# A change to a kernel

A Trainium2 kernel in Tile. Each change is traced through the code before it is run; then its result is given, and at the end why.

## The inputs

From the reference program:

~~~python
D_MODEL = 1024
BATCH = 1
SEQ = 256
DEPTH = 2
DEC_BATCH = 8
DEC_SEQ = 16
PAST_LEN = 256
CHUNK = 64
Q_BLOCK = 128
MLA_HEADS = 8
MLA_NOPE = 64
MLA_ROPE = 32
MLA_V = 64
MLA_Q_RANK = 384
MLA_KV_RANK = 256
ROPE_BASE = 10000.0
MLA_SCALE = (MLA_NOPE + MLA_ROPE) ** -0.5
GDN_HEADS = 4
GDN_DK = 64
GDN_DV = 64
GDN_CONV = 4
QKV_DIM = 2 * GDN_HEADS * GDN_DK + GDN_HEADS * GDN_DV
CONV_CH = 256
CONV_WIDTH = 31
D_MIX = MLA_HEADS * MLA_V + GDN_HEADS * GDN_DV + CONV_CH
D_FF = ((8 * D_MODEL // 3 + 255) // 256) * 256
DN_ALPHA = (2 * DEPTH) ** 0.25
DN_BETA = (8 * DEPTH) ** -0.25
IN_SIZES = (MLA_Q_RANK, MLA_KV_RANK, MLA_ROPE, QKV_DIM, GDN_HEADS, GDN_HEADS, GDN_HEADS * GDN_DV, 2 * CONV_CH)
D_IN = sum(IN_SIZES)
IN_SPLITS = tuple(int(s) for s in np.cumsum(IN_SIZES)[:-1])
kernel_name = 'hybrid_streaming_encoder_step'
~~~

## The kernel

This version passes the check below. Parts that the changes do not touch are left out, as marked.

~~~python
import math
from contextlib import ExitStack, contextmanager
import numpy as np
import concourse.bass as bass
import concourse.tile as tile
from concourse import mybir
from concourse._compat import with_exitstack
F32 = mybir.dt.float32
F32R = mybir.dt.float32r
BF16 = mybir.dt.bfloat16
I32 = mybir.dt.int32
AF = mybir.ActivationFunctionType
OP = mybir.AluOpType
AX = mybir.AxisListType
D = 1024
ALPHA = 4 ** 0.25
SCALE = 96 ** -0.5
DFF = 2816
NEG = -1.0e30
C_CQ, C_CKV, C_QKV, C_BAZ, C_GLU, C_GATE = 0, 384, 672, 1440, 1704, 1960
K_ID, K_ONE, K_BLK = 0, 128, 256
K_UT, K_SL, K_UTC, K_MN = 384, 640, 896, 1024
K_M4, K_L1, K_IND, K_PAR, K_HD, K_MH = 1152, 1156, 1220, 1230, 1232, 1234
K_COS, K_SIN, K_KP = 1236, 1332, 1428
K_CF, K_SF = 1429, 1701
K_T16 = 1973
K_N = 2101
# ... lines 28 to 35 left out
        same = p[:, None] // n == p[None, :] // n
# ... lines 37 to 63 left out
PRI = {
    'ffn': -28, 'cpost': -118, 'cq': -397, 'q2': 33, 'gdn': 425, 'uvo': -233, 'kv0': 238, 'gsam': -326, 'gk': 27,
    'cv1': 94, 'sat': -1046, 'ckv': -10, 'gso': -45, 'pat': 4, 'glu': -115, 'kvb': 308, 'taps': -7, 'inw': 415,
    'go': -194, 'gs2': -365, 'kvk': 181, 'puk': 226, 'glv': 128, 'go2': -19, 'pat7': -365, 'gf': 5, 'pat5': 49,
    'cpq1': 83, 'pat4': -720, 'cpost2': -147, 'cpost0': -812, 'sat0': -348, 'qkv2': -34, 'pat1': -288, 'ftx': -72,
    'ftx2': -156, 'gs3': 25, 'taps5': -37, 'go0': -766, 'q1': 92, 'pat0': -70, 'inw1': 437, 'qkv3': 75, 'cpost1': 19,
    'kbg': -206, 'gdn2': 190, 'inv': 192, 'taps3': 82, 'dec': -8, 'taps0': -393, 'gtx0': 1, 'cvo': 199, 'cpq0': -1449,
    'sat6': 345, 'gdn1': -21, 'cpq3': 4, 'go1': 211, 'pat6': -768, 'inw2': 175, 'cpq': 6, 'gtx3': 267, 'kpa': -93,
    'gtx2': -185, 'mat3': 9, 'ftx1': -6,
}
ENG = {
    'par': 's', 'yst': 's', 'kpp': 'a', 'kt2': 'a', 'rcq': 'd', 'pk': 'p', 'rck': 'd', 'Ps': 'a', 'qpe': 'p',
    'ckr': 'a', 'cwr': 'a', 'pkl': 's', 'qpm': 'p', 'ogd': 's', 'hst': 's', 'gw': 'a', 'cqn': 'a', 'uvr': 's',
    'zz': 'd', 'acc': 'd', 'xld': 'p', 'cqg': 'a', 'ogc': 's', 'scr': 'a', 'okv': 'a', 'gac': 'd', 'kn': 'd',
    'oL': 'd', 'scr2': 's', 'cbh': 'p', 'rln': 'p', 'cy': 'd', 'qc0': 'a', 'qc1': 'd', 'U': 'a', 'qpn': 'a',
    'rrr': 'p',
}
@with_exitstack
def encoder_step(ctx, tc, I, O):
    nc = tc.nc
    depth = I['w_in'].shape[0]
    mm = nc.tensor.matmul
    act, dve, pool, sp = nc.scalar, nc.vector, nc.gpsimd, nc.sync
    cst = ctx.enter_context(tc.tile_pool(name="cst", bufs=1))
    par = ctx.enter_context(tc.tile_pool(name="par", bufs=1))
    xtp = ctx.enter_context(tc.tile_pool(name="xtp", bufs=1))
    stm = ctx.enter_context(tc.tile_pool(name="stm", bufs=3))
    smp = ctx.enter_context(tc.tile_pool(name="smp", bufs=1))
    psp = ctx.enter_context(tc.tile_pool(name="psp", bufs=1, space=bass.MemoryType.PSUM))
    drp = ctx.enter_context(tc.tile_pool(name="drp", bufs=2, space=bass.MemoryType.DRAM))
    BANKS = {"g": 3, "G": 3, "K": 2}
    SMALL = {"Gs": 21, "Ks": 14, "Ms": 4, "Ls": 6}
    turn = [0, 0]
    NW = 3
    TAIL = 2
    def psum(name, tag):
        return psp.tile([128, 512], F32, name=name, tag=tag, bufs=BANKS[tag])
    def psum2(name):
        turn[0] += 1
        tags = "gKgKg"
        return psum(name, tags[turn[0] % len(tags)])
    def psum3(name):
        turn[1] += 1
        tags = "G"
        return psum(name, tags[turn[1] % len(tags)])
    def small(n, tag, name="s"):
        assert n <= 32
        return smp.tile([128, n], F32, name=name, tag=tag, bufs=SMALL[tag])
    def dram(src, off, ap):
        return bass.AP(tensor=src.tensor, offset=src.offset + off, ap=ap)
    def copy(o, i):
        act.activation(o, i, AF.Copy)
    def tt(o, a, b, op):
        dve.tensor_tensor(o, a, b, op=op)
    def stt(o, a, s, b, op0, op1):
        dve.scalar_tensor_tensor(o, a, s, b, op0=op0, op1=op1)
    def ts(o, a, s0, s1, op0, op1=None):
        if op1 is None:
            dve.tensor_scalar(o, a, s0, None, op0=op0)
        else:
            dve.tensor_scalar(o, a, s0, s1, op0=op0, op1=op1)
    def cp(site, o, i, d='a'):
        e = ENG.get(site, d)
        if e == 'a':
            act.activation(o, i, AF.Copy)
        else:
            (dve if e == 'd' else pool).tensor_copy(o, i)
    def scl(site, o, i, s, d='a'):
        if ENG.get(site, d) == 'a':
            act.activation(o, i, AF.Copy, scale=s)
        else:
            ts(o, i, s, None, OP.mult)
    def dq(site, d='p'):
        return {'p': pool, 's': sp, 'a': act}[ENG.get(site, d)]
    shift = [0]
    def at(name, i=''):
        sub = name + str(i)
        off = PRI.get(name, 0)
        if i != '':
            off += PRI.get(sub, 0)
        tc.cur_priority += off - shift[0]
        shift[0] = off
    def split(h, l, src):
        copy(h, src)
        tt(l, src, h.bitcast(F32), OP.subtract)
    def g3(out, lh, ll, rh, rl, first, last):
        mm(out, lh, rh, start=first, stop=False)
        mm(out, lh, rl, start=False, stop=False)
        mm(out, ll, rh, start=False, stop=last)
    ctab = cst.tile([128, K_N], F32, name="ctab")
# ... lines 154 to 156 left out
    identb = cst.tile([128, 128], BF16, name="identb")
    dve.tensor_copy(identb, ident)
    mnb = cst.tile([128, 128], BF16, name="mnb")
    def tr(out, in_, k=128):
        nc.tensor.transpose(out, in_, ident[:k, :k])
    def rpow(site, o, i, y, w):
        if ENG.get(site, 'p') == 'p':
            pool.tensor_tensor(o, i, mhalf.to_broadcast(list(i.shape)), op=OP.pow)
            return
        ts(y.bitcast(I32), i.bitcast(I32), 1, None, OP.logical_shift_right)
        ts(y.bitcast(I32), y.bitcast(I32), -1, 0x5f3759df, OP.mult, OP.add)
        for k in range(3):
            tt(w, y, y, OP.mult)
            stt(w, w, -0.5, i, OP.mult, OP.mult)
            stt(o if k == 2 else y, w, 1.5, y, OP.add, OP.mult)
    xsrc = [I['x_prompt'][0, 0:128, :], I['x_prompt'][0, 128:256, :], I['x_sample'].rearrange("b t d -> (b t) d")]
    def new_T(name):
        return (xtp.tile([128, 8, 384], F32R, name=name + "h", tag="Th"),
                xtp.tile([128, 8, 384], F32R, name=name + "l", tag="Tl"))
    def transpose_x(x, t, T, tags="KK"):
        for q in range(2):
            p = psum("pxT", tags[q])
            for k in range(4):
                tr(p[:, k * 128:(k + 1) * 128], x[:, t, (4 * q + k) * 128:(4 * q + k + 1) * 128])
            sl = (slice(None), slice(4 * q, 4 * q + 4), slice(t * 128, t * 128 + 128))
            split(T[0][sl], T[1][sl], p.rearrange("p (k c) -> p k c", k=4))
    def w_raw(src, nk, n):
        raw = stm.tile([128, 1024], F32, name="raw", tag="raw", bufs=2)
        v = raw[:, :nk * n].rearrange("p (k n) -> p k n", k=nk)
        sp.dma_start(v, src)
        return v
    def w_slots():
        return (stm.tile([128, 1024], F32R, name="whi", tag="whi", bufs=NW), stm.tile([128, 1024], F32R, name="wlo", tag="wlo", bufs=NW))
    def w_chunk(src, nk, n, slots=None):
        raw = w_raw(src, nk, n)
        hi, lo = (a[:, :nk * n].rearrange("p (k n) -> p k n", k=nk) for a in slots or w_slots())
        if nk > 1:
            for k in range(nk):
                split(hi[:, k], lo[:, k], raw[:, k])
        else:
            for c in (slice(0, n // 2), slice(n // 2, n)):
                split(hi[:, :, c], lo[:, :, c], raw[:, :, c])
        return hi, lo
    def w_pair(w, c0):
        wr = w.rearrange("(k p) c -> p k c", p=128)
        ch = [[a.rearrange("p (k n) -> p k n", k=8) for a in w_slots()] for _ in range(2)]
        for j in range(2):
            raw = w_raw(wr[:, 4 * j:4 * j + 4, c0:c0 + 256], 4, 256)
            for m in range(2):
                split(ch[m][0][:, 4 * j:4 * j + 4, :], ch[m][1][:, 4 * j:4 * j + 4, :],
                      raw[:, :, m * 128:m * 128 + 128])
        return ch
    def feat(ch, T, tags, staged=False):
        outs = [psum("pf", tag) for tag in tags]
        for r in ((slice(0, 256), slice(256, 384)) if staged else (slice(0, 384),)):
            for o, (h, l) in zip(outs, ch):
                for k in range(8):
                    g3(o[:, r], h[:, k, :], l[:, k, :], T[0][:, k, r], T[1][:, k, r], k == 0, k == 7)
        return outs
    def tok_major(w, c0, n, T, evac, tags="ggg"):
        wr = w.rearrange("(k p) c -> p k c", p=128)
        kk = 1024 // n
        ps = [psum("pt", tag) for tag in tags]
        for k0 in range(0, 8, kk):
            nk = min(kk, 8 - k0)
            h, l = w_chunk(wr[:, k0:k0 + nk, c0:c0 + n], nk, n)
            for t in range(3):
                for k in range(k0, k0 + nk):
                    sl = (slice(None), k, slice(t * 128, t * 128 + 128))
                    g3(ps[t][:, :n], T[0][sl], T[1][sl], h[:, k - k0, :], l[:, k - k0, :], k == 0, k == 7)
        for t in range(3):
            evac(t, ps[t])
# ... lines 229 to 245 left out
    def one_k(p, e, lhs, t, n, hfs=(0, 1)):
        j, k, h, l = e
        sl = (slice(None), k, slice(t * 128, t * 128 + 128))
        for hf in hfs:
            c = slice(hf * 512, hf * 512 + 512)
            g3(p[hf], lhs[0][sl], lhs[1][sl], h[:, 0, c], l[:, 0, c], j == 0, j == n - 1)
# ... lines 252 to 274 left out
    def bcast_load(dst, src, n, site='lnp'):
        dq(site, 's').dma_start(dst, dram(src, 0, [[0, 128], [1, n]]))
    xT = new_T("xT")
    with tc.tile_pool(name="x0", bufs=1, side="right", reuse_waits="tile") as x0p:
        x = x0p.tile([128, 3, D], F32, name="x0")
# ... lines 280 to 283 left out
    for L in range(depth):
        left, gl_, ge_, k2_, k3_, cv_ = (ExitStack() for _ in range(6))
        def new_pool(stack, name, side):
            return stack.enter_context(tc.tile_pool(name=f"{name}{L}", bufs=1, side=side, reuse_waits="tile"))
        k1p = new_pool(left, "k1", "left")
        glp = new_pool(gl_, "gl", "right")
        gep = new_pool(ge_, "ge", "right")
        def tl(pool_, tag, bufs, n, name, dt=F32):
            return pool_.tile([128, n], dt, name=name, tag=tag, bufs=bufs)
        def gt(name, n=256):
            return tl(glp, "gt" if n <= 256 else "gx", 8 if n <= 256 else 1, max(n, 256), name)[:, :n]
        def gl(name):
            return tl(glp, "gl", 9, 256, name)
        def ga(name):
            return tl(glp, "ga", 1, 1024, name)
        def gq(name, n):
            return tl(gep, "gq", 4, 512, name)[:, :n]
        w_in = I['w_in'][L]
        at('qkv')
        QK = [tl(glp, "qk", 2, 1152, f"QK{b}").rearrange("p (w c) -> p w c", w=3) for b in range(2)]
        kf, vf, sq = [], [], [None] * 4
        gst = par.tile([128, 6, 27], F32, name="gst")
        for blks, c in (((2, 3), 256), ((0, 1), 0), ((4, 5), 512)):
# ... lines 307 to 317 left out
            if c == 256:
# ... lines 319 to 322 left out
                ghw = par.tile([128, 6, 28], F32, name="ghw")
                pv = p[:, 0:192].rearrange("p (b c) -> p b c", b=6)
                dve.tensor_copy(ghw, pv[:, :, 0:28])
                qg = par.tile([128, 3], F32, name="qg")
# ... lines 327 to 371 left out
        b4 = [128, 4, 64]
        pkv = []
        for t in range(3):
            p = psum("pkv", "G")
            for b in range(2):
                tr(p[:, b * 128:b * 128 + 128], kf[b][:, t * 128:t * 128 + 128])
                tr(p[:, 256 + b * 128:384 + b * 128], vf[b][:, t * 128:t * 128 + 128])
            pkv.append(p)
        abc = par.tile([128, 8], F32, name="abc", tag="abc", bufs=2)
        bcast_load(abc[:, 0:4], I['gdn_a_log'][L], 4, 'par')
        bcast_load(abc[:, 4:8], I['gdn_dt_bias'][L], 4, 'par')
        nea = par.tile([128, 4], F32, name="nea", tag="nea", bufs=2)
        act.activation(nea, abc[:, 0:4], AF.Exp)
        ts(nea, nea, -1.0, None, OP.mult)
        gnh = par.tile([128, 64], F32, name="gnh", tag="gnh", bufs=2)
        bcast_load(gnh, I['gdn_norm'][L], 64, 'par')
        ts(gnh, gnh, 0.5, None, OP.mult)
        kvnb = par.tile([128, 256], F32, name="kvnb")
        bcast_load(kvnb, I['mla_kv_norm'][L], 256, 'par')
        at('baz')
        bas = small(24, "Gs", "bas").rearrange("p (t c) -> p t c", t=3)
        zz = [tl(glp, "zz", 3, 256, f"zz{t}") for t in range(3)]
        def ev_baz(t, p):
            copy(bas[:, t, :], p[:, 0:8])
            copy(zz[t], p[:, 8:264])
        tok_major(w_in, C_BAZ, 264, xT, ev_baz)
        at('gf')
        beta = small(12, "Gs", "beta").rearrange("p (t h) -> p t h", t=3)
        act.activation(beta, bas[:, :, 0:4], AF.Tanh, scale=0.5)
# ... lines 401 to 411 left out
        AA, KT_, BV, KB = [], [], [], []
        scr = drp.tile([96, 256], F32, name="scr")
        scr2 = drp.tile([96, 512], F32, name="scr2")
        nbk = small(12, "Gs", "nbk").rearrange("p (t h) -> p t h", t=3)
        stt(nbk, beta, -1.0, rr[:, :, 4:8], OP.mult, OP.mult)
        for t in range(3):
            kv = pkv[t][:, 0:256].rearrange("p (h d) -> p h d", h=4)
            kb = gt("kb").rearrange("p (h d) -> p h d", h=4)
            tt(kb, kv, nbk[:, t, :, None].to_broadcast(b4), OP.mult)
            KB.append(kb)
            kn = gl("kn").rearrange("p (h d) -> p h d", h=4)
            tt(kn, kv, rr[:, t, 4:8, None].to_broadcast(b4), OP.mult)
            KT_.append(kn)
            bv = gl("bv").rearrange("p (h d) -> p h d", h=4)
            tt(bv, pkv[t][:, 256:512].rearrange("p (h d) -> p h d", h=4), beta[:, t, :, None].to_broadcast(b4), OP.mult)
            BV.append(bv)
            p = psum("pkT", "G")
            for b in range(2):
                tr(p[:, b * 128:b * 128 + 128], kb[:, 2 * b:2 * b + 2, :].rearrange("p h d -> p (h d)"))
            for b in range(2):
                copy(QK[b][:, 1, t * 128:t * 128 + 128], p[:, b * 128:b * 128 + 128])
        at('dec')
        p = psum("pG", "G")
        p2 = psum("pG", "G")
        gU = gt("gU", 512).rearrange("p (a i) -> p a i", a=8)
        tt(gU, g[:, 0:2, :].rearrange("p t h -> p (t h)")[:, :, None].to_broadcast([128, 8, 64]),
           ctab[:, None, K_UTC:K_UTC + 64].to_broadcast([128, 8, 64]), OP.mult)
        mm(p2, ctab[:, K_BLK:K_BLK + 128], gU, start=True, stop=False)
        for t in range(3):
            s = t // 2
            mm(p[:, t * 8:t * 8 + 4], ctab[:, K_UT + 128 * s:K_UT + 128 * s + 128], g[:, t, :])
            mm(p[:, t * 8 + 4:t * 8 + 8], ctab[:, K_SL + 128 * s:K_SL + 128 * s + 128], g[:, t, :])
        gU = gt("gU", 512)[:, 0:256].rearrange("p (h i) -> p h i", h=4)
        tt(gU, g[:, 2, :, None].to_broadcast(b4), ctab[:, None, K_UTC + 64:K_UTC + 128].to_broadcast(b4), OP.mult)
        gc = small(16, "Gs", "gc").rearrange("p (a b) -> p a b", a=8)
        tt(gc, g[:, 0:2, :].rearrange("p t h -> p (t h)")[:, :, None].to_broadcast([128, 8, 2]),
# ... lines 448 to 456 left out
        mm(p[:, 256:512], ctab[:, K_BLK:K_BLK + 128], gU, start=True, stop=False)
        mm(p[:, 256:512], identb, mnb[:, None, 64:128].to_broadcast(b4), start=False, stop=True)
        Dm = []
        for t in range(3):
            d = gt("Dm").rearrange("p (h i) -> p h i", h=4)
            for h in range(4):
                src = p2[:, t * 256 + h * 64:t * 256 + h * 64 + 64] if t < 2 else p[:, 256 + h * 64:320 + h * 64]
                act.activation(d[:, h, :], src, AF.Exp, bias=nG[:, t, h:h + 1])
            Dm.append(d)
        eg = small(24, "Gs", "eg").rearrange("p (t c) -> p t c", t=3)
        act.activation(eg, p[:, 0:24].rearrange("p (t c) -> p t c", t=3), AF.Exp)
        gam = [eg[:, t, 0:4] for t in range(3)]
        gv = small(8, "Gs", "gv").rearrange("p (t a b) -> p t a b", t=2, a=2)
        gv2 = small(16, "Gs", "gv2").rearrange("p (a b) -> p a b", a=2)
# ... lines 471 to 475 left out
        for t in range(3):
            at('mat', t)
            pa = [psum("pAA", "G") for _ in range(2)]
            for a in range(2):
                for s_ in range(2):
                    r0 = s_ * 64
                    for r in range(2):
                        c0 = t * 128 + r * 64
                        mm(pa[s_][r * 64:r * 64 + 64, a * 128:a * 128 + 128], kf[a][r0:r0 + 64, c0:c0 + 64],
                           QK[a][r0:r0 + 64, 0:2, c0:c0 + 64])
            tt(Dm[t], Dm[t], rr[:, t, 4:8, None].to_broadcast(b4), OP.mult)
            aa = tl(glp, "aa", 3, 512, "aa").rearrange("p (h a i) -> p h a i", h=4, a=2)
            for s_ in range(2):
                tt(aa[:, s_:4:2], pa[s_][:, 0:256].rearrange("p (h a i) -> p h a i", h=2, a=2),
# ... lines 490 to 526 left out
        TT = []
        m4 = ctab[:, None, K_M4:K_M4 + 4, None].to_broadcast([128, 4, 4, 16])
        for t in range(3):
# ... lines 530 to 546 left out
            for h in range(4):
                for r in range(2):
                    rs = slice(r * 64, r * 64 + 64)
                    mm(p[rs, h * 64:h * 64 + 64], n1[rs, h, :], Tf[rs, h, :])
            P1 = gt("P1").rearrange("p (h i) -> p h i", h=4)
            copy(P1, p[:, 0:256].rearrange("p (h i) -> p h i", h=4))
            p = psum("pL", "G")
            for h in range(4):
# ... lines 555 to 561 left out
            for h in range(4):
                for r in range(2):
                    q0 = r * 64
                    mm(p[q0 + 32:q0 + 64, h * 32:h * 32 + 32], AA[t][q0:q0 + 32, h, 1, 32:64], Tf[q0:q0 + 32, h, 0:32])
            P2 = gt("P2")[:, 0:128]
            for r in range(2):
                copy(P2[r * 64 + 32:r * 64 + 64], p[r * 64 + 32:r * 64 + 64, 0:128])
            p = psum("pL", "G")
            for h in range(4):
                for r in range(2):
                    q0 = r * 64
                    mm(p[q0:q0 + 32, h * 32:h * 32 + 32], P2[q0 + 32:q0 + 64, h * 32:h * 32 + 32],
                       Tt[q0 + 32:q0 + 64, h, 32:64])
            for r in range(2):
                q0 = r * 64
                dve.tensor_copy(Tt[q0:q0 + 32, :, 32:64],
                                p[q0:q0 + 32, 0:128].rearrange("p (h i) -> p h i", h=4))
        at('gdn')
        mT = new_T("mT")
        for t in range(3):
            th = gt("zth")
            act.activation(th, zz[t], AF.Tanh, scale=0.5)
            stt(zz[t], th, 1.0, zz[t], OP.add, OP.mult)
            v = zz[t].rearrange("p (h d) -> p h d", h=4)
            (pool if ENG.get('zz', 'p') == 'p' else dve).tensor_tensor(v, v, gnh[:, None, :].to_broadcast([128, 4, 64]), op=OP.mult)
        def gdn_out(t, o2):
            s2 = gt("s2").rearrange("p (h d) -> p h d", h=4)
            act.activation(s2, o2, AF.Square)
            so = small(20, "Gs", "so").rearrange("p (a h) -> p a h", a=5)
            dve.tensor_reduce(so[:, 0, :], s2, axis=AX.X, op=OP.add)
            r8 = small(8, "Gs", "r8").rearrange("p (a h) -> p a h", a=2)
            ts(r8[:, 0, :], rr[:, t, 0:4], 0.125, None, OP.mult)
            stt(r8[:, 1, :], r8[:, 0, :], 1.0 / 64, r8[:, 0, :], OP.mult, OP.mult)
            tt(so[:, 1, :], so[:, 0, :], r8[:, 1, :], OP.mult)
            ts(so[:, 1, :], so[:, 1, :], 1e-6, None, OP.add)
            rpow('rso', so[:, 2, :], so[:, 1, :], so[:, 3, :], so[:, 4, :])
            tt(so[:, 2, :], so[:, 2, :], r8[:, 0, :], OP.mult)
            tt(o2, o2, so[:, 2, :, None].to_broadcast(b4), OP.mult)
            tt(o2, o2, zz[t].rearrange("p (h d) -> p h d", h=4), OP.mult)
            p = psum("pgo", "G")
            for b in range(2):
                tr(p[:, b * 128:b * 128 + 128], o2[:, 2 * b:2 * b + 2, :].rearrange("p h d -> p (h d)"))
            sl = (slice(None), slice(4, 6), slice(t * 128, t * 128 + 128))
            split(mT[0][sl], mT[1][sl], p[:, 0:256].rearrange("p (k c) -> p k c", k=2))
        S = None
        for c in range(4):
            at('gdn', c)
            t, r = c // 2, c % 2
            rs = slice(r * 64, r * 64 + 64)
            c0 = t * 128 + r * 64
            if r == 0:
                o2 = gt("o2").rearrange("p (h d) -> p h d", h=4)
                U = gt("U").rearrange("p (h d) -> p h d", h=4)
                R = gt("R").rearrange("p (h d) -> p h d", h=4)
            if c:
                pk = [psum("pkS", "G") for _ in range(2)]
                for w in range(2):
                    for h in range(4):
                        r0 = (h % 2) * 64
                        q0 = w * 128 + (h // 2) * 64
                        mm(pk[h % 2][rs, q0:q0 + 64], QK[h // 2][r0:r0 + 64, 2 - 2 * w, c0:c0 + 64],
                           S[r0:r0 + 64, h // 2, :])
                for s in range(2):
                    tt(R[rs, s:4:2], BV[t][rs, s:4:2], pk[s][rs, 0:128].rearrange("p (h d) -> p h d", h=2), OP.add)
                Rc = R
            else:
                Rc = BV[0]
            py = psum("py", "G")
            for h in range(4):
                mm(py[rs, h * 64:h * 64 + 64], TT[t][rs, h, :], Rc[rs, h, :])
            cp('U', U[rs], py[rs, 0:256].rearrange("p (h d) -> p h d", h=4))
            pS = py[:, 256:384]
            for h in range(4):
                r0 = (h % 2) * 64
                mm(pS[r0:r0 + 64, (h // 2) * 64:(h // 2) * 64 + 64], KT_[t][rs, h, :], U[rs, h, :])
            Sn = gt("Sn")[:, 0:128].rearrange("p (a d) -> p a d", a=2)
            for a in range(2):
                if c:
# ... lines 640 to 645 left out
            if c:
                for s in range(2):
                    tt(o2[rs, s:4:2], pk[s][rs, 128:256].rearrange("p (h d) -> p h d", h=2),
                       gam[t][rs, s:4:2, None].to_broadcast([64, 2, 64]), OP.mult)
                tt(o2[rs], o2[rs], pov[rs], OP.add)
            else:
                dve.tensor_copy(o2[rs], pov[rs])
            S = Sn
            if r == 1:
                at('go', t)
                gdn_out(t, o2)
        for s in range(2):
            dq('ogd').dma_start(O['gdn_prompt'][L, 0].rearrange("(a s) k v -> s k a v", s=2)[s], S[s * 64:s * 64 + 64])
        at('gsam')
        S0 = ga("S0").rearrange("p (a b v) -> p a b v", a=2, b=8)
        for s in range(2):
            for a in range(2):
                dq('S0').dma_start(S0[s * 64:s * 64 + 64, a], I['state_gdn'][L].rearrange("b h k v -> h k b v")[2 * a + s])
        p = psum("pxs", "G")
        for a in range(2):
            for b in range(8):
                q0 = a * 256 + b * 32
                for s in range(2):
                    r0 = s * 64
                    mm(p[r0:r0 + 64, q0:q0 + 32], S0[r0:r0 + 64, a, b, :],
                       QK[a][r0:r0 + 64, 0:3:2, 256 + 16 * b:272 + 16 * b])
        xs = tl(glp, "gx", 1, 512, "xs").rearrange("p (w a t) -> p w a t", w=2, a=2)
        for a in range(2):
            copy(xs[:, :, a, :].rearrange("p w (b t) -> p w b t", b=8),
                 p[:, a * 256:a * 256 + 256].rearrange("p (b w t) -> p w b t", b=8, w=2))
        p = psum("pxt", "G")
        for w in range(2):
            for a in range(2):
                tr(p[:, (w * 2 + a) * 128:(w * 2 + a) * 128 + 128], xs[:, w, a, :])
        at('gs2')
        R2 = gt("R2").rearrange("p (h d) -> p h d", h=4)
        tt(R2, BV[2], p[:, 256:512].rearrange("p (h d) -> p h d", h=4), OP.add)
        o2 = gt("o2s").rearrange("p (h d) -> p h d", h=4)
        tt(o2, p[:, 0:256].rearrange("p (h d) -> p h d", h=4), gam[2][:, :, None].to_broadcast(b4), OP.mult)
        p = psum("pu2", "G")
        for h in range(4):
            for r in range(2):
                rs = slice(r * 64, r * 64 + 64)
                mm(p[rs, h * 64:h * 64 + 64], TT[2][rs, h, :], R2[rs, h, :])
        U2 = gt("U2").rearrange("p (h d) -> p h d", h=4)
        copy(U2, p[:, 0:256].rearrange("p (h d) -> p h d", h=4))
        p = psum("po2", "G")
        for h in range(4):
            for r in range(2):
                rs = slice(r * 64, r * 64 + 64)
                mm(p[rs, h * 64:h * 64 + 64], AA[2][rs, h, 0, :], U2[rs, h, :])
        tt(o2, o2, p[:, 0:256].rearrange("p (h d) -> p h d", h=4), OP.add)
        at('go', 2)
        gdn_out(2, o2)
        at('gs3')
        Kp = []
        for q in range(2):
            o = gt("Kp").rearrange("p (h d) -> p h d", h=4)
            ts(o, KT_[2], ctab[:, K_PAR + q:K_PAR + q + 1], None, OP.mult)
            Kp.append(o)
        tt(S0, S0, gls[2][:, :, :, None].to_broadcast([128, 2, 8, 64]), OP.mult)
        for gj in range(2):
            ps2 = [psum("pS2", "G") for _ in range(2)]
            for a in range(2):
                for q in range(2):
                    q0 = a * 128 + q * 64
                    for s in range(2):
                        for gi in (2 * gj, 2 * gj + 1):
                            g0 = gi * 32
                            mm(ps2[gi % 2][s * 64:s * 64 + 64, q0:q0 + 64], Kp[q][g0:g0 + 32, 2 * a + s, :],
                               U2[g0:g0 + 32, 2 * a + s, :])
            for gi in (2 * gj, 2 * gj + 1):
                tt(S0[:, :, 2 * gi:2 * gi + 2], S0[:, :, 2 * gi:2 * gi + 2],
                   ps2[gi % 2][:, 0:256].rearrange("p (a b v) -> p a b v", a=2, b=2), OP.add)
        for a in range(2):
            for s in range(2):
                dq('ogd').dma_start(O['gdn_sample'][L].rearrange("b h k v -> h k b v")[2 * a + s],
                               S0[s * 64:s * 64 + 64, a])
        at('kv0')
        ckt = [tl(k1p, "ckt", 3, 256, f"ckv{t}") for t in range(3)]
        cT = tl(k1p, "cT", 1, 512, "cT").rearrange("p (k c) -> p k c", k=2)
        cTs = tl(k1p, "cTs", 1, 256, "cTs").rearrange("p (k c) -> p k c", k=2)
        kpT = tl(k1p, "kpT", 1, 384, "kpT")
        kps = [par.tile([128, 128], F32, name=f"kp{t}") for t in range(3)]
        for t in range(3):
            pool.memset(kps[t], 0.0)
            if t < 2:
                pool.tensor_copy(kps[t][:, 33 - t:128:64], ctab[:, K_KP:K_KP + 1].to_broadcast([128, 2]))
        def rope(o, i, t, n, r=1.0):
            a = tl(k1p, "rp", 1, 256, "rp").rearrange("p (w h c) -> p w h c", w=2, h=4)[:, :, 0:n, :]
            stt(a[:, 0], i, r, ctab[:, None, K_COS + 32 * t:K_COS + 32 * t + 32].to_broadcast([128, n, 32]), OP.mult, OP.mult)
            for f in range(2):
                stt(a[:, 1, :, 16 * f:16 * f + 16], i[:, :, 16 - 16 * f:32 - 16 * f], r,
                    ctab[:, None, K_SIN + 32 * t + 16 * f:K_SIN + 32 * t + 16 * f + 16].to_broadcast([128, n, 16]), OP.mult, OP.mult)
            if n == 4:
                a = a.rearrange("p w (h e) c -> p w h e c", e=2)
            tt(o, a[:, 0], a[:, 1], OP.add)
        def rms_scale(p, n, junk, name, eps=1e-6):
            v = small(5, "Ks", name)
            act.activation(junk, p, AF.Square, accum_out=v[:, 0:1])
            ts(v[:, 1:2], v[:, 0:1], 1.0 / n, eps, OP.mult, OP.add)
            rpow(name, v[:, 2:3], v[:, 1:2], v[:, 3:4], v[:, 4:5])
            return v[:, 2:3]
# ... lines 749 to 751 left out
        def k15(name, dt=F32):
            return tl(k3p, "k2k", 4, 512, name, dt)[:, 0:384]
        def ua(name):
            t_ = tl(k3p, "ua", 4, 1024, name)
            return t_.rearrange("p (k c) -> p k c", k=2)
        uvr = ua("uvr")
        dq('uvr').dma_start(uvr, I['w_uv'][L].rearrange("(k p) h d -> p k (h d)", p=128))
        ukr = ua("ukr")
        dq('uvr').dma_start(ukr, I['w_uk'][L].rearrange("(k p) h d -> p k (h d)", p=128))
        at('cq')
        cqb = tl(k1p, "qL", 1, 2048, "cq", F32R)
        cqh = cqb[:, 0:1152].rearrange("p (k c) -> p k c", k=3)
        cql = cqb[:, 1152:1920].rearrange("p (k c) -> p k c", k=2)
        cq2 = tl(k1p, "sp", 4, 384, "cq2", F32R)
        sr = [None] * 3
        srs = par.tile([128, 8], F32, name="srs")
        rosc = [drp.tile([128, 384], F32, name=f"ros{w}") for w in range(2)]
        def ev_cq(t, p):
            cn = k15("cqn")
            cp('cqn', cn, p[:, 0:384])
            sr[t] = rms_scale(cn, 384 * SCALE ** 2, k15("cqj"), "rcq", 1e-6 / SCALE ** 2)
            if t == 2:
                sb = small(8, "Ks", "srb")
                ts(sb, ctab[:, K_IND + 2:K_IND + 10], sr[2], None, OP.mult)
                p = psum("psr", "K")
                mm(p[:, 0:8], ctab[:, K_T16:K_T16 + 128], sb)
                dve.tensor_copy(srs, p[:, 0:8])
            q = psum("pcq", "K")
            for k in range(3):
                tr(q[:, k * 128:k * 128 + 128], cn[:, k * 128:k * 128 + 128])
            c = slice(t * 128, t * 128 + 128)
            qv = q[:, 0:384].rearrange("p (k c) -> p k c", k=3)
            copy(cqh[:, :, c], qv)
            tt(cql[:, :, c], qv[:, 0:2], cqh[:, 0:2, c].bitcast(F32), OP.subtract)
            tt(cq2[:, c], qv[:, 2], cqh[:, 2, c].bitcast(F32), OP.subtract)
        tok_major(w_in, C_CQ, 384, xT, ev_cq)
        at('ckv')
        def ev_ckv(t, p):
            raw = tl(cvp, "cd", 4, 384, "ckr")
            cp('ckr', raw[:, 0:288], p[:, 0:288])
            r = rms_scale(raw[:, 0:256], 256, ckt[t], "rck")
            stt(ckt[t], raw[:, 0:256], r, kvnb, OP.mult, OP.mult)
            kv = kps[t].rearrange("p (a c) -> p a c", a=2)
            rope(kv[:, 0:1, 0:32], raw[:, None, 256:288], t, 1)
            copy(kv[:, 1, 0:32], kv[:, 0, 0:32])
            if t < 2:
                dq('okv').dma_start(O['ckv_prompt'][L, 0, t * 128:t * 128 + 128, :], ckt[t])
                dq('okv').dma_start(O['kpe_prompt'][L, 0, t * 128:t * 128 + 128, :], kps[t][:, 0:32])
            else:
                dq('okv').dma_start(O['ckv_sample'][L].rearrange("b t c -> (b t) c"), ckt[t])
                dq('okv').dma_start(O['kpe_sample'][L].rearrange("b t c -> (b t) c"), kps[t][:, 0:32])
            q = psum("pck", "K")
            for k in range(2):
                tr(q[:, k * 128:k * 128 + 128], ckt[t][:, k * 128:k * 128 + 128])
            tr(q[:, 256:384], kps[t])
            qv = q[:, 0:256].rearrange("p (k c) -> p k c", k=2)
            if t < 2:
                copy(cT[:, :, t * 128:t * 128 + 128], qv)
            else:
                copy(cTs, qv)
            copy(kpT[:, t * 128:t * 128 + 128], q[:, 256:384])
        tok_major(w_in, C_CKV, 288, xT, ev_ckv)
        at('cv1')
        cwr = tl(cvp, "cc", 2, 256, "cwr")
        dq('cwr').dma_start(cwr[0:31], I['conv_w'][L])
        for i, n in enumerate(('conv_b', 'conv_ln_g', 'conv_ln_b')):
            dq('cwr').dma_start(cwr[31 + i:32 + i], I[n][L][None, :])
        p = psum("pcw", "K")
        for b in range(2):
            tr(p[:, b * 64:b * 64 + 34], cwr[0:34, b * 128:b * 128 + 128], 34)
        cw = par.tile([128, 2, 36], F32, name="cw")
        pv = p[:, 0:128].rearrange("p (b c) -> p b c", b=2)
        dve.tensor_copy(cw[:, :, 0:34], pv[:, :, 0:34])
        ts(cw[:, :, 34:36], pv[:, :, 32:34], 0.5, None, OP.mult)
# ... lines 826 to 830 left out
        for m in range(2):
            o = tl(cvp, "cd", 4, 384, "sg")
            act.activation(o, gp[m][:, 0:384], AF.Tanh, scale=0.5)
            ts(o, o, 1.0, 0.5, OP.add, OP.mult)
            sg.append(o)
        at('glv')
        ap_ = feat(w_pair(w_in, C_GLU), xT, "gg")
        cst30 = tl(cvp, "cb2", 2, 540, "cst30").rearrange("p (m c) -> p m c", m=2)
        cbs = []
        for m in range(2):
            cb = tl(cvp, "cb", 2, 1104, "cb").rearrange("p (s c) -> p s c", c=46)
            cs = cb[:, 16:24]
            pool.memset(cb[:, 0, 0:30], 0.0)
            pool.memset(cb[:, 1, 0:14], 0.0)
            p = psum("phs", "K")
            for a in range(2):
                tr(p[:, a * 120:a * 120 + 120], hst[0:120, a, m * 128:m * 128 + 128], 120)
            copy(cs[:, :, 0:30], p[:, 0:240].rearrange("p (b w) -> p b w", b=8))
            tt(cb[:, :, 30:46], ap_[m][:, 0:384].rearrange("p (s t) -> p s t", t=16),
               sg[m].rearrange("p (s t) -> p s t", t=16), OP.mult)
            cp('cbh', cb[:, 1:16, 14:30], cb[:, 0:15, 30:46])
            cp('cbh', cb[:, 2:16, 0:14], cb[:, 0:14, 32:46])
            copy(cst30[:, m, 0:30], cb[:, 15, 16:46])
            copy(cst30[:, m, 30:270].rearrange("p (b w) -> p b w", b=8), cs[:, :, 16:46])
            cbs.append(cb)
        at('cvo')
        for j, (r0, n) in enumerate(((0, 30), (30, 120), (150, 120))):
            p = psum("pcs", "K")
            for m in range(2):
                tr(p[0:n, m * 128:m * 128 + 128], cst30[:, m, r0:r0 + n])
            o = tl(cvp, "cc", 2, 256, "cso")
            copy(o[0:n], p[0:n, 0:256])
            if j == 0:
                dq('ocv').dma_start(O['conv_prompt'][L, 0], o[0:30])
# ... lines 865 to 867 left out
        V = ua("V")
# ... lines 869 to 897 left out
        for e, r0 in ((0, 96), (1, 32)):
# ... lines 899 to 902 left out
        def q_block(h0, nh, c0, n):
            raw = stm.tile([128, 1024], F32, name="raw", tag="raw", bufs=2)
# ... lines 905 to 939 left out
        for w in range(2):
            for g_ in range(4):
                r0, c0 = 32 * g_ + 16 * w, 256 + 32 * g_
                dq('qro', 's').dma_start(qx[r0:r0 + 16], rosc[w].rearrange("(h i) c -> i h c", h=8)[:, :, c0:c0 + 32])
        for u in range(2):
            cp('qpe', qpe[:, u], qx[:, :, 16 * u:16 * u + 16], 'p')
        for e in range(2):
            for w in range(2):
                r0 = 64 * (1 - e) + 16 * w
                dq('qro', 's').dma_start(qT[r0:r0 + 16, :, e, :], rv[w][e][:, :, 0:256])
        for u in range(2):
            for m, p in enumerate(q_block(4 * u, 4, 0, 64)):
                cp('qsn', qs[:, 2 * u + m, :], p[:, 256:384])
                for e in range(2):
                    cp('qpn', qT[e * 64:e * 64 + 64, 2 * u + m, e, :], p[e * 64:e * 64 + 64, 0:256])
        at('qlat')
        qL = tl(k1p, "qL", 1, 2048, "qL").rearrange("p (k b c) -> p k b c", k=2, b=8)
        for j in range(2):
# ... lines 958 to 964 left out
            for k in range(2):
                for e in range(2):
                    copy(qL[:, k].rearrange("p b (a e t) -> p e a b t", e=2, a=4)[:, e, 2 * j:2 * j + 2],
                         pq[e][:, k * 256:k * 256 + 256].rearrange("p (a b t) -> p a b t", a=2, b=8))
        def scores(t, a):
# ... lines 970 to 977 left out
            P_ = tl(k3p, "k2k", 4, 512, "P")[:, 0:2 * n].rearrange("p (e c) -> p e c", e=2)
# ... lines 979 to 981 left out
            dve.reciprocal(mx[:, 3, :], mx[:, 2, :])
            for e in range(2):
                scl('Pn', P_[:, e, :], P_[:, e, :], mx[:, 3, e:e + 1], 'd')
            return t, a, P_
        def values(t, a, P_):
            nt = t + 1
            p = psum2("pPT")
            for e in range(2):
                for k in range(nt):
                    tr(p[:, (e * nt + k) * 128:(e * nt + k) * 128 + 128], P_[:, e, k * 128:k * 128 + 128])
            PT = tl(k3p, "k2k", 4, 512, "PT")
            cp('PT', PT[:, 0:256 * nt], p[:, 0:256 * nt])
            po = psum2("ppv")
            for k in range(nt):
                for e in range(2):
                    vc = slice((2 * a + e) * 64, (2 * a + e) * 64 + 64)
                    mm(po[e * 64:e * 64 + 64, 0:128], V[:, k, vc], PT[:, (e * nt + k) * 128:(e * nt + k) * 128 + 128],
                       start=k == 0, stop=k == nt - 1)
            split(mT[0][:, a, t * 128:t * 128 + 128], mT[1][:, a, t * 128:t * 128 + 128], po[:, 0:128])
        at('kpa')
        kpa = []
        for u in range(2):
            pk = gl("pk").rearrange("p (k b c) -> p k b c", k=2, b=4)
            ck = I['cache_mla_kpe'][L].rearrange("(g u) (k p) c -> u k p g c", u=2, k=2)
            for k in range(2):
                dq('pkl', 's').dma_start(pk[:, k], ck[u, k])
            p = psum3("pkp")
            for k in range(2):
                tr(p[:, k * 128:k * 128 + 128], pk[:, k].rearrange("p b c -> p (b c)"))
            kp = tl(k1p, "kpa", 2, 272, f"kpa{u}")
            cp('kpp', kp[:, 0:256], p[:, 0:256])
            for g_ in range(4):
                b = 2 * g_ + u
                cp('kpp2', kp[32 * g_:32 * g_ + 32, 256:272], kpT[0:32, 256 + 16 * b:272 + 16 * b], 'p')
            kpa.append(kp)
        def past(b):
            pn = tl(glp, "aa", 3, 512, "pn").rearrange("p (k c) -> p k c", k=2)
            dq('pnl', 's').dma_start(pn, I['cache_mla_ckv'][L, b].rearrange("(k p) c -> p k c", p=128))
            kt = tl(k1p, "kk", 2, 544, "kk").rearrange("p (k c) -> p k c", k=2)
            p = psum3("ppn")
            for c in range(2):
                for k in range(2):
                    tr(p[:, c * 256 + k * 128:c * 256 + k * 128 + 128], pn[:, k, c * 128:c * 128 + 128])
            cp('kt', kt[:, :, 0:256], p.rearrange("p (k c) -> p k c", k=2))
            cp('kt2', kt[:, :, 256:272], cTs[:, :, 16 * b:16 * b + 16], 'p')
            return pn, kt
        def s_scores(b, pn, kt):
# ... lines 1029 to 1036 left out
            E = tl(glp, "gx", 1, 512, "E")
            act.activation(E[:, 0:272], p[:, 0:272], AF.Exp, bias=mx[:, 1:2], scale=srs[:, b:b + 1], accum_out=mx[:, 2:3])
            dve.reciprocal(mx[:, 3:4], mx[:, 2:3])
            P_ = tl(k1p, "sp", 4, 384, "Ps")
            pool.memset(P_[:, 256:384], 0.0)
            scl('Ps', P_[:, 0:256], E[:, 0:256], mx[:, 3:4], 'd')
            scl('Ps2', P_[:, 256 + 16 * b:272 + 16 * b], E[:, 256:272], mx[:, 3:4], 'd')
            return b, pn, P_
        def s_values(b, pn, P_):
            p = psum3("pPs")
            for k in range(3):
                tr(p[:, k * 128:k * 128 + 128], P_[:, k * 128:k * 128 + 128])
            PT = tl(k1p, "sp", 4, 384, "PTs")
            cp('PTs', PT, p[:, 0:384], 'd')
            p = psum3("poL")
            for k in range(2):
                o = p[:, k * 128:k * 128 + 128]
                c = slice(k * 128, k * 128 + 128)
                mm(o, pn[:, 0, c], PT[:, 0:128], start=True, stop=False)
                mm(o, pn[:, 1, c], PT[:, 128:256], start=False, stop=False)
                mm(o, ckt[2][:, c], PT[:, 256:384], start=False, stop=True)
            cp('oL', qL[:, :, b, :], p[:, 0:256].rearrange("p (k c) -> p k c", k=2))
        prev, sprev = None, None
        at('sat')
        nxt = past(0)
        lag = 3
        for i in range(9 + lag):
# ... lines 1064 to 1081 left out
        for a in range(4):
            p = psum("pos", "G")
            for k in range(2):
                for e in range(2):
                    c0 = (2 * a + e) * 64
                    mm(p[e * 64:e * 64 + 64, 0:128], uvr[:, k, c0:c0 + 64],
                       qL[:, k].rearrange("p b (a e t) -> p e a b t", e=2, a=4)[:, e, a], start=k == 0, stop=k == 1)
            split(mT[0][:, a, 256:384], mT[1][:, a, 256:384], p[:, 0:128])
        at('taps')
        cva = []
        for m in range(2):
# ... lines 1093 to 1100 left out
            for w in range(1, 31):
                if w % 8 == 0:
                    at('taps', 4 * m + w // 8)
                stt(av, cb[:, :, w:w + 16], cw[:, m, w:w + 1], av, OP.mult, OP.add)
            cva.append(acc)
        at('cpost')
        cps = [psum("pcb", "K") for _ in range(2)]
# ... lines 1108 to 1140 left out
        def ln_params(g, b):
            gb, bb = fp.tile([128, D], F32, name="lng"), fp.tile([128, D], F32, name="lnb")
            bcast_load(gb, g, D)
            bcast_load(bb, b, D)
            return gb, bb
        def ffn_T():
            return [fp.tile([128, 3072], F32R, name="x1" + i, tag="x1" + i) for i in "hl"]
        def ffn_l():
            return fp.tile([128, 22 * 384], F32R, name="hl", tag="hl")
        x1T = [a.rearrange("p (k c) -> p k c", k=8) for a in ffn_T()]
        hh = fp.tile([128, 22, 384], F32R, name="hh")
        fsl = [fp.tile([128, 384], F32, name="fs", tag="fs", bufs=3) for _ in range(1)]
        hl = ffn_l()
        room1 = [(hl[:, i * 2048:i * 2048 + 1024], hl[:, i * 2048 + 1024:i * 2048 + 2048]) for i in range(3)]
        x = fp.tile([128, 3, D], F32, name="x")
# ... lines 1156 to 1158 left out
        def fin1(t, ps):
            layernorm(x, t, ps, gb, bb)
            at('ftx', t)
            transpose_x(x, t, x1T)
            at('wout')
# ... lines 1164 to 1168 left out
        def silu(p):
            s = fsl.pop() if fsl else fp.tile([128, 384], F32, name="fs", tag="fs", bufs=3)
            act.activation(s, p[:, 0:384], AF.Silu)
            return s
        def gated(j, s, p):
            h = fp.tile([128, 384], F32, name="fh", tag="fh", bufs=2)
            tt(h, s, p[:, 0:384], OP.mult)
            split(hh[:, j, :], hl[:, j, :], h)
# ... lines 1177 to 1185 left out
        if not last:
            xT = new_T("xT")
            xsp = drp.tile([3, 128, D], F32, name="xsp")
            xsrc = [xsp[t] for t in range(3)]
        def fin2(t, ps):
            layernorm(x, t, ps, gb2, bb2)
            at('gtx', t)
            if not last:
                transpose_x(x, t, xT)
                dq('xst', 's').dma_start(xsrc[t], x[:, t, :])
                at('ffn')
            else:
                o = O['y_prompt'][0, t * 128:t * 128 + 128, :] if t < 2 else O['y_sample'].rearrange("b t d -> (b t) d")
                for hf in range(2):
                    c = slice(hf * 512, hf * 512 + 512)
                    dq('yst', 's').dma_start(o[:, c], x[:, t, c])
        wide(I['w_down'][L], list(range(22)), (hh, hl), fin2, room2)
        ffn.close()
_INS = ['x_prompt', 'x_sample', 'cache_mla_ckv', 'cache_mla_kpe', 'state_gdn', 'state_gdn_conv', 'state_conv',
# ... lines 1205 to 1207 left out
def _outs(depth):
    return [('y_prompt', (1, 256, 1024)), ('y_sample', (8, 16, 1024)),
            ('ckv_prompt', (depth, 1, 256, 256)), ('kpe_prompt', (depth, 1, 256, 32)),
            ('gdn_prompt', (depth, 1, 4, 64, 64)), ('gdn_conv_prompt', (depth, 1, 3, 768)),
            ('conv_prompt', (depth, 1, 30, 256)),
            ('ckv_sample', (depth, 8, 16, 256)), ('kpe_sample', (depth, 8, 16, 32)),
            ('gdn_sample', (depth, 8, 4, 64, 64)), ('gdn_conv_sample', (depth, 8, 3, 768)),
            ('conv_sample', (depth, 8, 30, 256))]
def _build(inputs):
    import concourse.bacc as _bacc
    nc = _bacc.Bacc("TRN2", target_bir_lowering=False, num_devices=1)
    arrays, I, O = {}, {}, {}
    for name in _INS + ['consts']:
        a = _constants() if name == 'consts' else np.ascontiguousarray(inputs[name])
        arrays[f"in_{name}_dram"] = a
        I[name] = nc.dram_tensor(f"in_{name}_dram", a.shape, mybir.dt.from_np(a.dtype), kind="ExternalInput").ap()
    for name, shape in _outs(inputs['w_in'].shape[0]):
        O[name] = nc.dram_tensor(f"out_{name}_dram", shape, F32, kind="ExternalOutput").ap()
# ... lines 1226 to 1228 left out
def kernel(**inputs):
    from concourse.bass_utils import run_bass_kernel_spmd as _run
    nc, arrays = _build(inputs)
    r = _run(nc, [arrays], core_ids=[0])
    return tuple(r.results[0][f"out_{name}_dram"] for name, _ in _outs(inputs['w_in'].shape[0]))
~~~

## The check

Each version is built for the chip and then run in the instruction-level simulator with its race detector on. The run must end, and the outputs must be finite and agree with the reference within bounds. A version can fail by a data race, a semaphore race, a deadlock, NaN or inf, wrong values, a read of memory that it has not written, or a refusal by the build. The simulator fills memory that was never written with NaN and refuses most reads of bytes that still belong to an earlier tile. Tile gives a tile its slot at its first write; tiles of one tag take their slots in the order in which the code first writes them, while other ready work may be reordered; a deadlock over slots is found when the kernel is built.

## Change 1, to the kernel above

~~~diff
--- before.py
+++ after.py
@@ -76,7 +76,7 @@
     'ckr': 'a', 'cwr': 'a', 'pkl': 's', 'qpm': 'p', 'ogd': 's', 'hst': 's', 'gw': 'a', 'cqn': 'a', 'uvr': 's',
     'zz': 'd', 'acc': 'd', 'xld': 'p', 'cqg': 'a', 'ogc': 's', 'scr': 'a', 'okv': 'a', 'gac': 'd', 'kn': 'd',
     'oL': 'd', 'scr2': 's', 'cbh': 'p', 'rln': 'p', 'cy': 'd', 'qc0': 'a', 'qc1': 'd', 'U': 'a', 'qpn': 'a',
-    'rrr': 'p',
+    'rrr': 'p', 'rso': 'p', 'rcv': 'p',
 }
 @with_exitstack
 def encoder_step(ctx, tc, I, O):
@@ -425,11 +425,13 @@
             bv = gl("bv").rearrange("p (h d) -> p h d", h=4)
             tt(bv, pkv[t][:, 256:512].rearrange("p (h d) -> p h d", h=4), beta[:, t, :, None].to_broadcast(b4), OP.mult)
             BV.append(bv)
+            at('kbx', t)
             p = psum("pkT", "G")
             for b in range(2):
                 tr(p[:, b * 128:b * 128 + 128], kb[:, 2 * b:2 * b + 2, :].rearrange("p h d -> p (h d)"))
             for b in range(2):
                 copy(QK[b][:, 1, t * 128:t * 128 + 128], p[:, b * 128:b * 128 + 128])
+            at('gf')
         at('dec')
         p = psum("pG", "G")
         p2 = psum("pG", "G")
@@ -598,6 +600,7 @@
             tt(so[:, 2, :], so[:, 2, :], r8[:, 0, :], OP.mult)
             tt(o2, o2, so[:, 2, :, None].to_broadcast(b4), OP.mult)
             tt(o2, o2, zz[t].rearrange("p (h d) -> p h d", h=4), OP.mult)
+            at('gox', t)
             p = psum("pgo", "G")
             for b in range(2):
                 tr(p[:, b * 128:b * 128 + 128], o2[:, 2 * b:2 * b + 2, :].rearrange("p h d -> p (h d)"))
@@ -661,22 +664,26 @@
         for s in range(2):
             for a in range(2):
                 dq('S0').dma_start(S0[s * 64:s * 64 + 64, a], I['state_gdn'][L].rearrange("b h k v -> h k b v")[2 * a + s])
+        Qm = []
+        for q in range(2):
+            at('gqm', q)
+            t_ = [gt("Qm").rearrange("p (w g q t) -> p w g q t", w=2, g=4, q=2) for _ in range(2)]
+            for a in range(2):
+                pool.memset(t_[a][:, :, :, 1 - q, :], 0.0)
+                for w in range(2):
+                    cp('Qm', t_[a][:, w, :, q, :],
+                       QK[a][:, 2 * w, 256:384].rearrange("p (g q t) -> p g q t", g=4, q=2)[:, :, q, :])
+            Qm.append([x_.rearrange("p w g q t -> p w (g q t)") for x_ in t_])
+        at('gsam')
         p = psum("pxs", "G")
-        for a in range(2):
-            for b in range(8):
-                q0 = a * 256 + b * 32
-                for s in range(2):
-                    r0 = s * 64
-                    mm(p[r0:r0 + 64, q0:q0 + 32], S0[r0:r0 + 64, a, b, :],
-                       QK[a][r0:r0 + 64, 0:3:2, 256 + 16 * b:272 + 16 * b])
-        xs = tl(glp, "gx", 1, 512, "xs").rearrange("p (w a t) -> p w a t", w=2, a=2)
-        for a in range(2):
-            copy(xs[:, :, a, :].rearrange("p w (b t) -> p w b t", b=8),
-                 p[:, a * 256:a * 256 + 256].rearrange("p (b w t) -> p w b t", b=8, w=2))
-        p = psum("pxt", "G")
-        for w in range(2):
-            for a in range(2):
-                tr(p[:, (w * 2 + a) * 128:(w * 2 + a) * 128 + 128], xs[:, w, a, :])
+        for q in range(2):
+            for w in range(2):
+                for a in range(2):
+                    for g_ in range(4):
+                        for s in range(2):
+                            r0, c0 = s * 64, (w * 4 + 2 * a + s) * 64
+                            mm(p[32 * g_:32 * g_ + 32, c0:c0 + 64], Qm[q][a][r0:r0 + 64, w, 32 * g_:32 * g_ + 32],
+                               S0[r0:r0 + 64, a, 2 * g_ + q, :], start=q == 0, stop=q == 1)
         at('gs2')
         R2 = gt("R2").rearrange("p (h d) -> p h d", h=4)
         tt(R2, BV[2], p[:, 256:512].rearrange("p (h d) -> p h d", h=4), OP.add)
@@ -704,19 +711,17 @@
             ts(o, KT_[2], ctab[:, K_PAR + q:K_PAR + q + 1], None, OP.mult)
             Kp.append(o)
         tt(S0, S0, gls[2][:, :, :, None].to_broadcast([128, 2, 8, 64]), OP.mult)
-        for gj in range(2):
-            ps2 = [psum("pS2", "G") for _ in range(2)]
-            for a in range(2):
-                for q in range(2):
-                    q0 = a * 128 + q * 64
-                    for s in range(2):
-                        for gi in (2 * gj, 2 * gj + 1):
-                            g0 = gi * 32
-                            mm(ps2[gi % 2][s * 64:s * 64 + 64, q0:q0 + 64], Kp[q][g0:g0 + 32, 2 * a + s, :],
-                               U2[g0:g0 + 32, 2 * a + s, :])
-            for gi in (2 * gj, 2 * gj + 1):
-                tt(S0[:, :, 2 * gi:2 * gi + 2], S0[:, :, 2 * gi:2 * gi + 2],
-                   ps2[gi % 2][:, 0:256].rearrange("p (a b v) -> p a b v", a=2, b=2), OP.add)
+        ps2 = [psum("pS2", "G") for _ in range(2)]
+        for a in range(2):
+            for q in range(2):
+                for s in range(2):
+                    for gi in range(4):
+                        g0, q0 = gi * 32, a * 256 + (gi % 2 * 2 + q) * 64
+                        mm(ps2[gi // 2][s * 64:s * 64 + 64, q0:q0 + 64], Kp[q][g0:g0 + 32, 2 * a + s, :],
+                           U2[g0:g0 + 32, 2 * a + s, :])
+        for j in range(2):
+            tt(S0[:, :, 4 * j:4 * j + 4], S0[:, :, 4 * j:4 * j + 4],
+               ps2[j].rearrange("p (a b v) -> p a b v", a=2, b=4), OP.add)
         for a in range(2):
             for s in range(2):
                 dq('ogd').dma_start(O['gdn_sample'][L].rearrange("b h k v -> h k b v")[2 * a + s],
@@ -776,6 +781,7 @@
                 p = psum("psr", "K")
                 mm(p[:, 0:8], ctab[:, K_T16:K_T16 + 128], sb)
                 dve.tensor_copy(srs, p[:, 0:8])
+            at('cqx', t)
             q = psum("pcq", "K")
             for k in range(3):
                 tr(q[:, k * 128:k * 128 + 128], cn[:, k * 128:k * 128 + 128])
@@ -784,6 +790,7 @@
             copy(cqh[:, :, c], qv)
             tt(cql[:, :, c], qv[:, 0:2], cqh[:, 0:2, c].bitcast(F32), OP.subtract)
             tt(cq2[:, c], qv[:, 2], cqh[:, 2, c].bitcast(F32), OP.subtract)
+            at('cq')
         tok_major(w_in, C_CQ, 384, xT, ev_cq)
         at('ckv')
         def ev_ckv(t, p):
@@ -800,6 +807,7 @@
             else:
                 dq('okv').dma_start(O['ckv_sample'][L].rearrange("b t c -> (b t) c"), ckt[t])
                 dq('okv').dma_start(O['kpe_sample'][L].rearrange("b t c -> (b t) c"), kps[t][:, 0:32])
+            at('ckx', t)
             q = psum("pck", "K")
             for k in range(2):
                 tr(q[:, k * 128:k * 128 + 128], ckt[t][:, k * 128:k * 128 + 128])
@@ -810,6 +818,7 @@
             else:
                 copy(cTs, qv)
             copy(kpT[:, t * 128:t * 128 + 128], q[:, 256:384])
+            at('ckv')
         tok_major(w_in, C_CKV, 288, xT, ev_ckv)
         at('cv1')
         cwr = tl(cvp, "cc", 2, 256, "cwr")
@@ -991,6 +1000,7 @@
                     tr(p[:, (e * nt + k) * 128:(e * nt + k) * 128 + 128], P_[:, e, k * 128:k * 128 + 128])
             PT = tl(k3p, "k2k", 4, 512, "PT")
             cp('PT', PT[:, 0:256 * nt], p[:, 0:256 * nt])
+            at('ppv', 4 * t + a)
             po = psum2("ppv")
             for k in range(nt):
                 for e in range(2):
@@ -1048,6 +1058,7 @@
                 tr(p[:, k * 128:k * 128 + 128], P_[:, k * 128:k * 128 + 128])
             PT = tl(k1p, "sp", 4, 384, "PTs")
             cp('PTs', PT, p[:, 0:384], 'd')
+            at('poL', b)
             p = psum3("poL")
             for k in range(2):
                 o = p[:, k * 128:k * 128 + 128]
~~~

### Trace

1. The diff, hunk by hunk.
- ENG: adds `'rso': 'p'`, `'rcv': 'p'`.
- `at('kbx')`, `at('gf')`, `at('gox')`: priority shifts around "pkT" and "pgo".
- gsam: four new "Qm" tiles of tag "gt"; "pxs" becomes a two-pass accumulation with the operands swapped; `xs` (tag "gx") and "pxt" (tag "G") are removed.
- gs3: "pS2" goes from four tiles to two, all 512 columns used, with a new mapping of `gi` to bank.
- `at('cqx')`, `at('cq')`, `at('ckx')`, `at('ckv')`, `at('ppv')`, `at('poL')`: priority shifts.

2. ENG. `rpow` tests `ENG.get(site, 'p') == 'p'`, so 'rso' already ran on GpSimd and the entry repeats the default. The site 'rcv' is in left-out lines. The printed helpers select only an engine from it.

3. The `at` calls. They change only `tc.cur_priority`. None of kbx, gox, gqm, cqx, ckx, ppv, poL is in PRI, so `off` is 0 there. Ordering between ready instructions moves; the data dependencies that Tile records stay the same. Same-tag tiles are still first written in code order, so the slot order is fixed by the code.

4. Qm contents. `gt("Qm")` has 256 columns, viewed as w=2, g=4, q=2, t=16. For q=0 the memset zeroes `[:, :, :, 1, :]` and the copies fill `[:, w, :, 0, :]`. For q=1 the halves swap. Every byte is written before the matmuls read it. The memset is GpSimd on SBUF, and `cp('Qm', ...)` defaults to ScalarE; both are legal. The source `QK[a][:, 2*w, 256:384]` takes planes 0 and 2, the planes of the old `0:3:2`. Column (g, q, t) is token 16·(2g+q)+t, so batch b = 2g+q.

5. Can tag "gt" (8 slots) deadlock? The four Qm tiles are live together, with R2 and o2s following. The final `S` (an Sn tile) is released by its output DMA, and the last o2, U, R by `gdn_out(1)` and the chunk loop, none of which needs Qm. Qm is released by the pxs matmuls, which need only Qm, S0 and a "G" bank. R2 and o2s make six. U2, s2 and the two Kp follow after the Qm release. Long-lived "gt" tiles from left-out lines (KB) cannot be counted. The printed lines show no cycle.

6. The new pxs indices. `c0 = (w*4 + 2*a + s)*64` runs 0..448, so head h = 2a+s sits at w·256 + h·64. Output partitions `32*g_` to `32*g_+32` are tokens. The later reads `p[:, 256:512]` (w=1) and `p[:, 0:256]` (w=0) as (h d) match what the removed transposes produced at `(w*2+a)*128` with (s, v) inside. The intended sum is Qm[0]·S0[b=2g] + Qm[1]·S0[b=2g+1], each filling 16 of the 32 rows and adding zero to the rest. The layout is right if the accumulation holds.

7. Do row tiles share a bank in pxs? `s` is the innermost loop. First matmul: q=0, w=0, a=0, g_=0, s=0, operands at partitions 0:64, output `p[0:32, 0:64]`. Second: s=1, operands at partitions 64:128, output `p[0:32, 64:128]`. The tile position row comes from the operands' start partition, so these are row tiles 0 and 64. Both write the single tile `p = psum("pxs", "G")`, one bank, quadrant 0. The Trainium skill, "PSUM — Partial Sum Buffer", states that different row tiles must not access one bank at the same time and that two TensorE writes from different row tiles of one tiling mode into one bank × quadrant raise a collision. Matmuls in different row groups run concurrently. Between two TensorE instructions Tile gives queue order only, and no semaphore stands between them. In the old code s=0 wrote partitions 0:64 and s=1 wrote 64:128, which are different quadrants, and elsewhere the kernel uses `pa[s_]` and `pk[h % 2]` for exactly this split. Here the pair is adjacent and repeats for each g_: 32 pairs over the 64 matmuls, the last at q=1, w=1, a=1, g_=3, columns 384:448 and 448:512 of quadrant 3. This is an unordered bank conflict on every schedule.

8. Does the accumulation hold, apart from step 7? All 32 matmuls of q=0 carry `start=True`. The same page states that a start clears the written-bits of the whole bank on the quadrants written. In quadrant 0 the eight q=0 writes land at columns 0, 64, ..., 448, each clearing the bits of the earlier ones. After q=0 only columns 448:512 have bits set. The q=1 matmuls have `start=False`, so columns 0:448 overwrite and only 448:512 add. The overwrite puts zeros in the rows of the even batches. R2 and o2 for batches 0, 2, 4, 6 lose the state term, except w=1, h=3. On a chip the values are finite and wrong, and reach `gdn_sample` and `y_sample`.

9. The new pS2 mapping. `gi` is now innermost with bank `ps2[gi // 2]`. For a=0, q=0, s=0: gi=0 reads partitions 0:32 and writes `ps2[0][0:64, 0:64]`; gi=1 reads partitions 32:64 and writes `ps2[0][0:64, 128:192]`. Two row tiles, one bank, quadrants 0 and 1, back to back. gi=2 and gi=3 (rows 64 and 96) do the same in `ps2[1]`. The old `ps2[gi % 2]` sent neighbours to different banks. This is a second conflict of the same kind.

10. pS2 indices. `q0 = a*256 + (gi%2*2 + q)*64`, largest 256+192 = 448, ending at 512. Batch 2gi+q equals 4j + (gi%2·2+q) with j = gi//2, which matches `S0[:, :, 4*j:4*j+4]` and the view (a=2, b=4, v=64). Each region is a single matmul, so cleared bits do no harm to it. Two tiles fit the three "G" banks. The arithmetic of this hunk is right.

11. Removed block. The copies into `xs` waited on the pxs matmuls and the transposes waited on those copies. R2 and o2 now read the pxs tile directly and Tile orders them after its writers. The write of S0 by `tt(S0, S0, gls[2]...)` still follows the matmuls that read it. Tag "gx" loses one user, which only frees its single slot earlier for `E`. Space in `glp` does not grow, since Qm uses existing slots.

12. Weighing. `_build` is partly left out, and no printed line shows a refusal at build. The first fault in execution is the bank conflict of step 7, at the second pxs matmul of layer 0, fixed by program order on TensorE. The lost accumulation of step 8 arises in the same block, and the conflict of step 9 comes later still. A slot deadlock on "gt" is possible only through unseen tiles. The version is expected to fail by a PSUM bank conflict.

Verdict before the run: it fails with a data race (chance of passing: 2 in 100).

### Result

The version failed with a data race.

~~~text
PsumBankConflict: PSUM bank conflict (core 0): PE WRITE(pxs_1163) and the earlier PE WRITE(pxs_1163) both use PSUM bank 5, partitions 0-31, and nothing orders them: the earlier instruction is PE instruction #843 and engine PE is only synchronized with PE instructions through #833. PSUM collision: two Tensor Engine matmuls from different row tiles (stationary operands at SBUF partitions 0 and 64, tiling mode 64x32) write the same PSUM bank quadrant (partitions 0-31 and 0-31) without ordering. The PE array runs different row tiles of one tiling mode concurrently; on trn2 this is NRT error 1004 (PSUM_COLLISION) at 4 or more fp32 columns per matmul and silently wrong sums at 1-2 columns.
Prior Instruction I-1164 :  PE Matmult wait:S[DMASW0_49]>=16 out=[dt.float32@pxs_1163_set:[[512, 32], [1, 64]]] in=[dt.float32@S0_1142_set:[[1024, 64], [1, 64]], dt.float32@Qm_1147_set:[[256, 64], [1, 32]]] start_tensor_calc=True stop_tensor_calc=False tile_size=(64, 32) tile_position=(0, 0) 
Current Instruction I-1165 :  PE Matmult wait:S[DMASW2_49]>=16 out=[dt.float32@pxs_1163_set+64:[[512, 32], [1, 64]]] in=[dt.float32@S0_1142_set+65536:[[1024, 64], [1, 64]], dt.float32@Qm_1147_set+16384:[[256, 64], [1, 32]]] start_tensor_calc=True stop_tensor_calc=False tile_size=(64, 32) tile_position=(64, 0) 
~~~

## Trying a fix

Step 7 found it: #843 and its successor are the first s=0 and s=1 matmuls, row tiles 0 and 64, both in bank 5, partitions 0-31. The repair needs one bank per s, adjacent q=0/q=1 pairs (step 8), and one row tile per pS2 bank (step 9).

~~~diff
--- before.py
+++ after.py
@@ -676,18 +676,21 @@
             Qm.append([x_.rearrange("p w g q t -> p w (g q t)") for x_ in t_])
         at('gsam')
-        p = psum("pxs", "G")
-        for q in range(2):
-            for w in range(2):
-                for a in range(2):
-                    for g_ in range(4):
+        px = [psum("pxs", "G") for _ in range(2)]
+        for w in range(2):
+            for a in range(2):
+                for g_ in range(4):
+                    for q in range(2):
                         for s in range(2):
-                            r0, c0 = s * 64, (w * 4 + 2 * a + s) * 64
-                            mm(p[32 * g_:32 * g_ + 32, c0:c0 + 64], Qm[q][a][r0:r0 + 64, w, 32 * g_:32 * g_ + 32],
+                            r0, c0 = s * 64, (w * 2 + a) * 64
+                            mm(px[s][32 * g_:32 * g_ + 32, c0:c0 + 64], Qm[q][a][r0:r0 + 64, w, 32 * g_:32 * g_ + 32],
                                S0[r0:r0 + 64, a, 2 * g_ + q, :], start=q == 0, stop=q == 1)
         at('gs2')
         R2 = gt("R2").rearrange("p (h d) -> p h d", h=4)
-        tt(R2, BV[2], p[:, 256:512].rearrange("p (h d) -> p h d", h=4), OP.add)
+        for s in range(2):
+            tt(R2[:, s:4:2], BV[2][:, s:4:2], px[s][:, 128:256].rearrange("p (a d) -> p a d", a=2), OP.add)
         o2 = gt("o2s").rearrange("p (h d) -> p h d", h=4)
-        tt(o2, p[:, 0:256].rearrange("p (h d) -> p h d", h=4), gam[2][:, :, None].to_broadcast(b4), OP.mult)
+        for s in range(2):
+            tt(o2[:, s:4:2], px[s][:, 0:128].rearrange("p (a d) -> p a d", a=2),
+               gam[2][:, s:4:2, None].to_broadcast([128, 2, 64]), OP.mult)
         p = psum("pu2", "G")
         for h in range(4):
@@ -712,15 +715,17 @@
             Kp.append(o)
         tt(S0, S0, gls[2][:, :, :, None].to_broadcast([128, 2, 8, 64]), OP.mult)
-        ps2 = [psum("pS2", "G") for _ in range(2)]
-        for a in range(2):
-            for q in range(2):
-                for s in range(2):
-                    for gi in range(4):
-                        g0, q0 = gi * 32, a * 256 + (gi % 2 * 2 + q) * 64
-                        mm(ps2[gi // 2][s * 64:s * 64 + 64, q0:q0 + 64], Kp[q][g0:g0 + 32, 2 * a + s, :],
-                           U2[g0:g0 + 32, 2 * a + s, :])
-        for j in range(2):
-            tt(S0[:, :, 4 * j:4 * j + 4], S0[:, :, 4 * j:4 * j + 4],
-               ps2[j].rearrange("p (a b v) -> p a b v", a=2, b=4), OP.add)
+        for gj in range(2):
+            ps2 = [psum("pS2", "G") for _ in range(2)]
+            for a in range(2):
+                for q in range(2):
+                    q0 = a * 128 + q * 64
+                    for s in range(2):
+                        for gi in (2 * gj, 2 * gj + 1):
+                            g0 = gi * 32
+                            mm(ps2[gi % 2][s * 64:s * 64 + 64, q0:q0 + 64], Kp[q][g0:g0 + 32, 2 * a + s, :],
+                               U2[g0:g0 + 32, 2 * a + s, :])
+            for gi in (2 * gj, 2 * gj + 1):
+                tt(S0[:, :, 2 * gi:2 * gi + 2], S0[:, :, 2 * gi:2 * gi + 2],
+                   ps2[gi % 2][:, 0:256].rearrange("p (a b v) -> p a b v", a=2, b=2), OP.add)
         for a in range(2):
             for s in range(2):
~~~

Each px tile receives one row tile only, and each q=1 matmul adds before another start clears its bits in that bank and quadrant. Columns end at 256, and heads s and s+2 are read back from px[s]. Two px tiles fit the three G banks, and their release needs no later bank. The pS2 loops return to the form that passed. Left-out users of tags G and gt remain the main risk of a slot cycle; it appears small. Chance of passing: 88 in 100.

The patched version passed the check.

The run confirms all three repairs together: a bank per `s`, adjacent `q` pairs, and one row tile per pS2 bank. Neither the pairing nor the pS2 edit was run alone, so neither is proven by itself, and the patched version was not run on a chip. It cures the fault without extra waits as its means. It gives up the change's two full pS2 tiles and their two joint additions; the swapped pxs operands and the dropped transposes stay.

## Why change 1 failed

The rule is that different row tiles of one tiling mode must not write one bank × quadrant at the same time, disjoint columns included; the message and the Trainium skill, "PSUM — Partial Sum Buffer", agree on it. Before the change `p[r0:r0 + 64, ...]` put s=0 and s=1 in different quadrants, and `ps2[gi % 2]` kept the two pS2 row tiles of each `gj` in different banks. A chip would be harmed: at 64 columns per matmul that page gives error 1004.

The trace in hindsight. Step 7 decided it, and named the exact pair of the message. The counts hold: 64 matmuls, 32 pairs, 32 starts, last columns 448:512. Two of the side remarks change nothing but need correction. Step 5 counts KB among the tiles from left-out lines, which is false: `kb = gt("kb")` and `KB.append(kb)` are printed, so its three "gt" tiles can be counted and only its later readers may be left out. Step 2 says that the printed helpers select only an engine, but `rpow` also changes its method when the site is not 'p'. The faults of steps 8 and 9 were not run to a report, since the conflict came first; the patched version has neither, with `q` inside `w`, `a` and `g_`, and `ps2[gi % 2]` restored. Steps 2, 5 and 12 rested on left-out lines ('rcv', the long-lived "gt" tiles, `_build`). The result settles step 5 and step 12: the kernel was built, so no slot deadlock on "gt" and no refusal.

To carry over. When a change swaps a matmul's operands or remaps its PSUM output, list for the matmuls that no wait separates the start partition of the operands and the bank and quadrant written. Different row tiles of one tiling mode that nothing orders need different banks or quadrants. Whatever the waits, a start must not fall between two matmuls of another accumulation in that bank and quadrant.
